# A change to a kernel

A Trainium2 kernel in raw Bass for eight cores. Each change is traced through the code before it is run; then its result is given, and at the end why.

## The inputs

From the reference program:

~~~python
D_MODEL = 1024
BATCH = 16
SEQ = 4096
DEPTH = 4
N_MIXERS = 3
N_CONV_LAYERS = (DEPTH + 2) // 3
N_SG_LAYERS = (DEPTH + 1) // 3
N_MLA_LAYERS = DEPTH // 3
CONV_WIDTH = 31
SG_CHUNK = 128
SG_GROUPS = 8
SG_DIM = D_MODEL
SG_GROUP_DIM = SG_DIM // SG_GROUPS
MLA_HEADS = 8
MLA_NOPE_DIM = 128
MLA_ROPE_DIM = 64
MLA_V_DIM = 128
MLA_QK_DIM = MLA_NOPE_DIM + MLA_ROPE_DIM
MLA_Q_RANK = 384
MLA_KV_RANK = 256
MLA_DOWN_DIM = MLA_Q_RANK + MLA_KV_RANK + MLA_ROPE_DIM
ROPE_THETA = 10000.0
ATTN_BLOCK = 128
D_FF = 4 * D_MODEL
EPS = 1e-6
kernel_name = "interleaved_conv_gmlp_mla_trunk"
def setup_inputs(seed: int = 0) -> dict:
    key = jax.random.key(seed)
    ks = jax.random.split(key, 32)
    f32 = jnp.float32
    res = (2.0 * DEPTH) ** -0.5
    def nrm(k, shape, scale):
        return jax.random.normal(k, shape, f32) * scale
    def gain(k, shape):
        return 1.0 + 0.05 * jax.random.normal(k, shape, f32)
    x = jax.random.normal(ks[0], (BATCH, SEQ, D_MODEL), f32)
    offset = jax.random.randint(ks[1], (BATCH, 1), 0, 1024, dtype=jnp.int32)
    positions = offset + jnp.arange(SEQ, dtype=jnp.int32)[None, :]
    nc, ns, nm = N_CONV_LAYERS, N_SG_LAYERS, N_MLA_LAYERS
    return {
        "x": x,
        "positions": positions,
        "mix_norm": gain(ks[2], (DEPTH, D_MODEL)),
        "conv_w_in": nrm(ks[3], (nc, D_MODEL, 2 * D_MODEL), D_MODEL ** -0.5),
        "conv_b_in": nrm(ks[4], (nc, 2 * D_MODEL), 0.02),
        "conv_dw": nrm(ks[5], (nc, CONV_WIDTH, D_MODEL), CONV_WIDTH ** -0.5),
        "conv_dw_b": nrm(ks[6], (nc, D_MODEL), 0.02),
        "conv_ln_g": gain(ks[7], (nc, D_MODEL)),
        "conv_ln_b": nrm(ks[8], (nc, D_MODEL), 0.02),
        "conv_w_out": nrm(ks[9], (nc, D_MODEL, D_MODEL), D_MODEL ** -0.5 * res),
        "conv_b_out": nrm(ks[10], (nc, D_MODEL), 0.02),
        "sg_w_in": nrm(ks[11], (ns, D_MODEL, 2 * SG_DIM), D_MODEL ** -0.5),
        "sg_b_in": nrm(ks[12], (ns, 2 * SG_DIM), 0.02),
        "sg_ln_g": gain(ks[13], (ns, SG_DIM)),
        "sg_ln_b": nrm(ks[14], (ns, SG_DIM), 0.02),
        "sg_w_spatial": nrm(ks[15], (ns, SG_GROUPS, SG_CHUNK, SG_CHUNK), SG_CHUNK ** -0.5),
        "sg_b_spatial": 1.0 + nrm(ks[16], (ns, SG_GROUPS, SG_CHUNK), 0.1),
        "sg_w_out": nrm(ks[17], (ns, SG_DIM, D_MODEL), SG_DIM ** -0.5 * res),
        "sg_b_out": nrm(ks[18], (ns, D_MODEL), 0.02),
        "mla_w_down": nrm(ks[19], (nm, D_MODEL, MLA_DOWN_DIM), D_MODEL ** -0.5),
        "mla_q_norm": gain(ks[20], (nm, MLA_Q_RANK)),
        "mla_kv_norm": gain(ks[21], (nm, MLA_KV_RANK)),
        "mla_w_uq": nrm(ks[22], (nm, MLA_Q_RANK, MLA_HEADS * MLA_QK_DIM), MLA_Q_RANK ** -0.5),
        "mla_w_ukv": nrm(ks[23], (nm, MLA_KV_RANK, MLA_HEADS * (MLA_NOPE_DIM + MLA_V_DIM)), MLA_KV_RANK ** -0.5),
        "mla_w_out": nrm(ks[24], (nm, MLA_HEADS * MLA_V_DIM, D_MODEL), (MLA_HEADS * MLA_V_DIM) ** -0.5 * res),
        "ffn_norm": gain(ks[25], (DEPTH, D_MODEL)),
        "ffn_w_up": nrm(ks[26], (DEPTH, D_MODEL, D_FF), D_MODEL ** -0.5),
        "ffn_w_down": nrm(ks[27], (DEPTH, D_FF, D_MODEL), D_FF ** -0.5 * res),
        "final_norm": gain(ks[28], (D_MODEL,)),
    }
~~~

## The kernel

This version passes the check below. Parts that the changes do not touch are left out, as marked.

~~~python
import math
import numpy as np
import concourse.bass as bass
import concourse.mybir as mybir
from concourse.bass_utils import run_bass_kernel_spmd
F32 = mybir.dt.float32
BF16 = mybir.dt.bfloat16
I32 = mybir.dt.int32
AF = mybir.ActivationFunctionType
ALU = mybir.AluOpType
D = 1024
DFF = 4096
EPS = 1e-6
# ... lines 14 to 20 stand in the diff
        self.name = name
        self.last_w = []
        self.readers = {}
        self.pend = None
class Eng:
    def __init__(self, name, eng, sem, inorder_self=False):
        self.name = name
        self.eng = eng
        self.sem = sem
        self.n = 0
        self.seen = {}
# ... lines 32 to 35 left out
        self.nins = 0
class DmaQ:
    def __init__(self, E, sems):
        self.E = E
        self.sems = [[s, 0] for s in sems]
        self.k = 0
class FW:
    def __init__(self, nc):
# ... lines 44 to 48 left out
        self.sp = Eng("sp", nc.sync, nc.alloc_semaphore("sem_sp"))
        self.q_sp = DmaQ(self.sp, [nc.alloc_semaphore(f"dsp{i}") for i in range(12)])
        self.q_pool = DmaQ(self.pool, [nc.alloc_semaphore(f"dpl{i}") for i in range(12)])
        self.q_act = DmaQ(self.act, [nc.alloc_semaphore(f"dac{i}") for i in range(6)])
    def _waits(self, E, reads, writes, extra=None, append=False):
        need = {}
        def req(ev):
# ... lines 56 to 58 left out
            if s is E.sem and E.inorder_self:
# ... lines 60 to 76 left out
        for k, (s, v) in need.items():
            if E.seen.get(k, 0) < v:
                E.eng.wait_ge(s, v)
                E.seen[k] = v
                E.nwait += 1
    def op(self, E, fn, reads=(), writes=(), signal=True, app=False):
        self._waits(E, reads, writes, append=app)
        ins = fn()
        E.nins += 1
        for t in reads:
            t.pend = E
            E.pend_r.append(t)
        for t in writes:
            t.pend = E
            E.pend_w.append(t)
        if signal:
            E.n += 1
            ins.then_inc(E.sem, 1)
            ev = (E.sem, E.n)
            k = id(E.sem)
            for t in E.pend_w:
                t.last_w = [o for o in t.last_w if app and o[0] is not E.sem] + [ev]
                t.readers = {}
                t.pend = None
            for t in E.pend_r:
                t.readers[k] = ev
                t.pend = None
            E.pend_r = []
            E.pend_w = []
        return ins
    def dma(self, Q, out_ap, in_ap, reads=(), writes=(), append=False, **kw):
        E = Q.E
        slot = Q.sems[Q.k % len(Q.sems)]
        Q.k += 1
        sem, cnt = slot
        extra = (sem, 16 * cnt) if cnt > 0 else None
        self._waits(E, reads, writes, extra, append=append)
        E.eng.dma_start(out=out_ap, in_=in_ap, **kw).then_inc(sem, 16)
        E.nins += 1
        slot[1] = cnt + 1
        ev = (sem, 16 * (cnt + 1))
        k = id(sem)
        for t in writes:
            if append:
                t.last_w.append(ev)
            else:
                t.last_w = [ev]
                t.readers = {}
# ... lines 125 to 130 stand in the diff
        self.t = ap
        self.lts = lts
        self.esz = esz
    @property
    def all(self):
        return self.lts
    def part(self, e0, n):
        b0, b1 = e0 * self.esz, (e0 + n) * self.esz
        return self.lts[b0 // GB:(b1 + GB - 1) // GB]
class Arena:
    def __init__(self, nc, name, nbytes):
        self.n = nbytes
        self.tt = nc.alloc_sbuf_tensor(name, [128, nbytes // 2], BF16)
        self.lts = [LT(f"{name}.{i}") for i in range((nbytes + GB - 1) // GB)]
    def view(self, off, shape, dt, dims=None):
        esz = 2 if dt == BF16 else 4
        n = 1
        for d_ in shape[1:]:
            n *= d_
        assert off % GB == 0 and off + n * esz <= self.n, (off, n * esz, self.n)
        ap = self.tt[0:shape[0], off // 2:(off + n * esz) // 2]
        if esz == 4:
            ap = ap.bitcast(dt)
        if len(shape) == 3:
            ap = ap.rearrange("p (a b) -> p a b", a=shape[1])
        elif len(shape) == 4:
            ap = ap.rearrange("p (a b c) -> p a b c", a=shape[1], b=shape[2])
        return V(ap, self.lts[off // GB:(off + n * esz + GB - 1) // GB], esz)
class One:
    def __init__(self, t, name):
        self.t = t
        self.lts = [LT(name)]
    @property
    def all(self):
        return self.lts
# ... lines 166 to 169 left out
UNIT = 16384
RING = {"conv": (0, 1, 2), "sg": (0, 1, 2), "mla": (0, 1, 2), "ffn": (0, 1, 2, 3, 4)}
class WMan:
# ... lines 173 to 175 left out
        self.free = [0, 1, 2, 3, 4]
# ... lines 177 to 198 left out
    def release(self, h):
        self.free.append(h[0])
        self.pump()
def build_program(S, NSEQ, layer_kinds):
    assert S % TB == 0 and NSEQ == 2
    NBT = S // TB
# ... lines 205 to 209 left out
    try:
        nc.allow_non_contiguous_dma("weight column slices")
    except Exception:
        pass
    fw = FW(nc)
    PE, ACT, DVE, POOL, SP = fw.pe, fw.act, fw.dve, fw.pool, fw.sp
    nL = len(layer_kinds)
    def din(name, shape, dt=F32):
        return nc.dram_tensor(name, list(shape), dt, kind="ExternalInput").ap()
    def dscr(name, shape, dt):
        return nc.dram_tensor(name, list(shape), dt, kind="Internal").ap()
# ... lines 221 to 231 stand in the diff
    swsT_d = din("sg_wsT", [128, 1024])
    sbs_d = din("sg_bs", [1024])
    mwd_d = din("mla_w_down", [D, 704])
    mwq_d = din("mla_w_uq", [384, 1536])
    mwkv_d = din("mla_w_ukv", [256, 2048])
    mwo_d = din("mla_w_out", [D, D])
    y_d = nc.dram_tensor("y", [NSEQ, D, S], F32, kind="ExternalOutput").ap()
# ... lines 239 to 251 stand in the diff
    UN = Arena(nc, "unit", NU * UNIT)
    MISC = Arena(nc, "misc", 16384)
    KRA = Arena(nc, "krb", 8192)
    lbx = Arena(nc, "lbx", 2048).view(0, [128, 2, TB], BF16)
    Xt = nc.alloc_sbuf_tensor("xt", [128, 2, 8, TB], F32)
    Xl = [[LT(f"x{s}.{c}") for c in range(8)] for s in range(2)]
    Ht = nc.alloc_sbuf_tensor("ht", [128, 2, 8, TB], BF16)
    Hl = [[LT(f"h{s}.{c}") for c in range(8)] for s in range(2)]
# ... lines 260 to 278 stand in the diff
    psb = [One(ps_t[:, i * 512:(i + 1) * 512], f"ps{i}") for i in range(8)]
    ps_k = [0]
    t_k = [0]
    def psum():
        b = psb[ps_k[0] % 6]
        ps_k[0] += 1
        return b
    def tmp():
        b = Tb[t_k[0] % NT]
        t_k[0] += 1
        return b
    bg = []
    def spawn(gen):
        t = Task(gen)
        bg.append(t)
        return t
    def tick():
        for t in list(bg):
            if t.done:
                continue
            try:
                next(t.gen)
            except StopIteration:
                t.done = True
                bg.remove(t)
    def finish(t):
        while not t.done:
            tick()
    def later(fn):
        def g():
            yield
            fn()
        spawn(g())
    def mm(p_ap, p, lhsT, rhs, start, stop, reads, signal):
        fw.op(PE, lambda: nc.tensor.matmul(p_ap, lhsT=lhsT, rhs=rhs, start=start, stop=stop),
              reads=reads, writes=p.all, signal=signal)
    def act(out, in_, func, reads, writes, app=False, **kw):
        fw.op(ACT, lambda: nc.scalar.activation(out=out, in_=in_, func=func, **kw), reads=reads, writes=writes, app=app)
    def tt(out, a, b, op, reads, writes):
        fw.op(DVE, lambda: nc.vector.tensor_tensor(out=out, in0=a, in1=b, op=op), reads=reads, writes=writes)
    def ts(out, a, s1, s2, op0, op1, reads, writes):
        kw = {} if op1 is None else {"op1": op1}
        fw.op(DVE, lambda: nc.vector.tensor_scalar(out=out, in0=a, scalar1=s1, scalar2=s2, op0=op0, **kw),
              reads=reads, writes=writes)
    def stt(out, a, sc, b, op0, op1, reads, writes, app=False):
        fw.op(DVE, lambda: nc.vector.scalar_tensor_tensor(out=out, in0=a, scalar=sc, in1=b, op0=op0, op1=op1),
              reads=reads, writes=writes, app=app)
    def vcopy(out, in_, reads, writes):
        fw.op(DVE, lambda: nc.vector.tensor_copy(out=out, in_=in_), reads=reads, writes=writes)
# ... lines 328 to 350 stand in the diff
        def f(u):
            v = UN.view(u * UNIT, [128, 8, 1024], BF16)
            fw.dma(fw.q_pool, v.t, src2d.rearrange("(k p) n -> p k n", p=128), writes=v.all)
            return v
        return f
    def w_mla_d(u):
        v = UN.view(u * UNIT, [128, 8, 768], BF16)
        src = mwd_d.rearrange("(k p) n -> p k n", p=128)
        fw.dma(fw.q_pool, v.t[:, :, 0:704], src, writes=v.all)
        fw.dma(fw.q_pool, v.t[:, :, 704:736], src[:, :, 672:704], writes=v.all, append=True)
        fw.dma(fw.q_pool, v.t[:, :, 736:768], src[:, :, 640:672], writes=v.all, append=True)
        return v
    def w_mla_q(u):
        v = UN.view(u * UNIT, [128, 3, 8, 256], BF16)
        src = mwq_d.rearrange("(k p) (h e) -> p k h e", p=128, e=192)
        for k in range(3):
            fw.dma(fw.q_pool, v.t[:, k, :, 0:192], src[:, k], writes=v.all, append=(k > 0))
# ... lines 368 to 370 left out
    def w_mla_kv(u):
        v = UN.view(u * UNIT, [128, 2, 2, 1024], BF16)
        src = mwkv_d.rearrange("(k p) (h w e) -> p k w h e", p=128, w=2, e=128)
# ... lines 374 to 378 left out
    def stage_loads(li):
        kind = layer_kinds[li]
        if kind == "conv":
            cj = li // 3
            m = [w_full(cwin_d[cj][:, 0:1024]), w_full(cwin_d[cj][:, 1024:2048]), w_full(cwout_d[cj])]
        elif kind == "sg":
            m = [w_full(swin_d[0][:, 0:1024]), w_full(swin_d[0][:, 1024:2048]), w_full(swout_d[0])]
        else:
            m = [w_mla_d, w_mla_q, w_mla_kv, w_full(mwo_d)]
        up = [w_full(wup_d[li][:, q * 1024:(q + 1) * 1024]) for q in range(4)]
        dn = [w_full(wdn_d[li][q * 1024:(q + 1) * 1024, :]) for q in range(4)]
        return [(kind, m), ("ffn", [up[0], up[1], dn[0], dn[1], up[2], up[3], dn[2], dn[3]])]
    WM = WMan([sg_ for bt in range(NBT) for li in range(nL) for sg_ in stage_loads(li)])
    out_evs = []
    def sqacc(s, c):
        if c == 0:
            act(AR[s].t[:], X(s, c), AF.Square, [Xl[s][c]], AR[s].all)
        else:
# ... lines 397 to 404 stand in the diff
                p.all + [Xl[s][oc]] + vecs.all, [Xl[s][oc]])
        if last:
            sqacc(s, oc)
    FHL = [MISC.view((12 + i) * GB, [128, TB], BF16) for i in range(2)]
    def norm_task(s, gk, done=None):
        yield
        yield
        if done is None:
            hi, lo, hl, ll = H(s, 0), H(s, 1), [Hl[s][0]], [Hl[s][1]]
        else:
            hi, lo, hl, ll = FHL[0].t, FHL[1].t, FHL[0].all, FHL[1].all
        vcopy(hi, AR[s].t[:], AR[s].all, hl)
        tt(lo, AR[s].t[:], hi, ALU.subtract, AR[s].all + hl, ll)
        yield
        yield
        p = psum()
        mm(p.t[:], p, ones.t[:], hi, True, False, ones.all + hl, False)
        mm(p.t[:], p, ones.t[:], lo, False, True, ones.all + ll, True)
        act(AR[s].t[:], p.t[:], AF.Ln, p.all + cst.all, AR[s].all, scale=1.0 / D, bias=cst.t[:, 0:1])
        act(AR[s].t[:], AR[s].t[:], AF.Exp, AR[s].all, AR[s].all, scale=-0.5)
        yield
        for c in range(8):
            if done is None:
                stt(H(s, c), X(s, c), vcol(gk + c), AR[s].t[:], ALU.mult, ALU.mult,
                    [Xl[s][c]] + AR[s].all + vecs.all, [Hl[s][c]])
            else:
                stt(X(s, c), X(s, c), vcol(gk + c), AR[s].t[:], ALU.mult, ALU.mult,
                    [Xl[s][c]] + AR[s].all + vecs.all, [Xl[s][c]])
                done(c)
            if c % 2 == 1:
                yield
# ... lines 436 to 443 left out
    def last_norm(s, bt):
        def store(c):
            out_evs.append(fw.dma(fw.q_sp, y_d[s, c * 128:(c + 1) * 128, bt * TB:(bt + 1) * TB], X(s, c),
                                  reads=[Xl[s][c]]))
# ... lines 448 to 459 left out
    def pre_stats(bt):
        for s in range(2):
# ... lines 462 to 486 left out
            yield
    def pre_apply(s, bt, ready):
        while not ready():
            yield
        bufs = [pre_load(s, 0, bt), pre_load(s, 1, bt)]
        yield
        for c in range(8):
            if c + 2 < 8:
                bufs.append(pre_load(s, c + 2, bt))
            b = bufs[c]
            stt(H(s, c), b.t, vcol(V_MIX + c), RN[s].t, ALU.mult, ALU.mult, b.all + RN[s].all + vecs.all, [Hl[s][c]])
            if c % 2 == 1:
                yield
    nt = [None, None]
    def next_norm(s, li, bt):
        if li < nL:
# ... lines 503 to 518 stand in the diff
        aT = [UN.view((5 + s) * UNIT, [128, 16, TB], BF16) for s in range(2)]
        up_done = [False, False]
        pre = li == nL - 1 and bt + 1 < NBT
        for h in range(2):
            for q in range(2):
                wu = WM.get()
                for s in range(2):
                    if h == 0 and q == 0:
                        finish(nt[s])
                    for fc in range(8):
                        p = psum()
                        for k in range(8):
                            mm(p.t[:], p, wu[1].t[:, k, fc * 128:(fc + 1) * 128], H(s, k), k == 0, k == 7,
                               wu[1].part(k * 1024, 1024) + [Hl[s][k]], k == 7)
                        t = tmp()
# ... lines 534 to 544 left out
            if h == 0 and pre:
                ps_ = spawn(pre_stats(bt + 1))
                nt[0] = spawn(pre_apply(0, bt + 1, lambda: ps_.done and up_done[0]))
                nt[1] = spawn(pre_apply(1, bt + 1, lambda: nt[0].done and up_done[1]))
            wd = [WM.get(), WM.get()]
            for s in range(2):
                for oc in range(8):
                    p = psum()
                    for k in range(16):
                        w = wd[k // 8][1]
                        mm(p.t[:], p, w.t[:, k % 8, oc * 128:(oc + 1) * 128], aT[s].t[:, k, :], k == 0, k == 15,
                           w.part((k % 8) * 1024, 1024) + aT[s].part(k * TB, TB), k == 15)
                    resid(s, oc, p, None, h == 1)
                    tick()
                if h == 1:
                    next_norm(s, li + 1, bt)
            WM.release(wd[0])
# ... lines 562 to 633 stand in the diff
                       wa[1].part(k * 1024, 1024) + [Hl[s][k]], k == 7)
                pg = psum()
                for k in range(8):
                    mm(pg.t[:], pg, wg[1].t[:, k, oc * 128:(oc + 1) * 128], H(s, k), k == 0, k == 7,
# ... lines 638 to 693 stand in the diff
        wu, wv = WM.get(), WM.get()
        uT = [UN.view((3 + s) * UNIT, [128, 8, TB], F32) for s in range(2)]
        vf = UN.view(5 * UNIT, [128, 4, D], F32)
        vn = [UN.view(6 * UNIT + s * 8192, [128, 4, D], BF16) for s in range(2)]
        bv = MISC.view(0, [128, D], F32)
        Bb = MISC.view(4 * GB, [128, 8, 128], F32)
        wsm = MISC.view(8 * GB, [128, 8, 128], BF16)
        fw.dma(fw.q_sp, bv.t, sbv_d.partition_broadcast(128), writes=bv.all)
        wsf = wsm.t.rearrange("p g t -> p (g t)")
        Bf = Bb.t.rearrange("p g t -> p (g t)")
        if bt == 0:
            fw.dma(fw.q_pool, wsf, swsT_d, writes=wsm.all)
            fw.dma(fw.q_sp, Bf, sbs_d.partition_broadcast(128), writes=Bb.all)
            tt(wsm.t, wsm.t, tri.t[:].unsqueeze(1).to_broadcast([128, 8, 128]), ALU.mult, wsm.all + tri.all, wsm.all)
            for hh in range(2):
                p = psum()
# ... lines 710 to 782 left out
        wo = WM.get()
        def hook(oc):
            if oc == 3:
                finish(tb)
                tick()
                tick()
                spart(1)
# ... lines 790 to 793 left out
    def rope_task(s, bt):
# ... lines 795 to 812 left out
        act(CS[s].t[64:128, :], A_.t[64:128, :], AF.Sin, A_.all + vecs.all, CS[s].all,
            scale=vecs.t[64:128, V_ROPE + 1:V_ROPE + 2])
        act(CS[s].t[0:64, :], B_.t[0:64, :], AF.Sin, B_.all + vecs.all, CS[s].all, scale=-1.0,
            bias=vecs.t[0:64, V_ROPE + 2:V_ROPE + 3])
# ... lines 817 to 821 left out
    def mla(li, bt):
# ... lines 823 to 934 left out
        scale = 192.0 ** -0.5
# ... lines 936 to 941 left out
        def qk(ix):
            s, h, pr, first, last, diag = items[ix]
# ... lines 944 to 960 left out
            if not diag:
                pa = ps_t[:, 1024 * (ix % 2):1024 * (ix % 2) + 1024].rearrange("p (b t) -> p b t", b=2)
# ... lines 963 to 987 left out
        def pv(ix):
            s, h, pr, first, last, diag = items[ix]
# ... lines 990 to 1020 left out
        wo = WM.get()
# ... lines 1022 to 1026 left out
        nt[s] = spawn(first_norm(s))
    for bt in range(NBT):
        for li in range(nL):
# ... lines 1030 to 1032 left out
            elif kind == "sg":
                sg(li, bt)
            else:
                mla(li, bt)
            if li + 1 < nL and layer_kinds[li + 1] == "mla":
                rope_t[0] = spawn(rope_both(bt))
            ffn(li, bt)
    while bg:
        tick()
    for (sem, v) in out_evs:
        if SP.seen.get(id(sem), 0) < v:
            nc.sync.wait_ge(sem, v)
            SP.seen[id(sem)] = v
    stats = {e.name: (e.nins, e.nwait) for e in (PE, ACT, DVE, POOL, SP)}
    return nc, stats
def _host_inputs(inp, core, nseq_per_core, S):
# ... lines 1049 to 1070 stand in the diff
    rc[96:128, 1] = 1.0
# ... lines 1072 to 1090 stand in the diff
    m["mla_w_out"] = np.ascontiguousarray(inp["mla_w_out"][0], dtype=f)
    return m
_CACHE = {}
def kernel(**inputs):
    S = inputs["x"].shape[1]
    B = inputs["x"].shape[0]
    nspc = B // NCORES
    key = (S, nspc)
    if key not in _CACHE:
        _CACHE[key] = build_program(S, nspc, ["conv", "sg", "mla", "conv"])[0]
# ... lines 1101 to 1104 stand in the diff
~~~

## The check

Each version is built for the chip and then run in the instruction-level simulator with its race detector on. The run must end, and the outputs must be finite and agree with the reference within bounds. A version can fail by a data race, a semaphore race, a deadlock, NaN or inf, wrong values, a read of memory that it has not written, or a refusal by the build. The simulator fills memory that was never written with NaN and refuses most reads of bytes that still belong to an earlier tile.

## Change 1, to the kernel above

~~~diff
--- before.py
+++ after.py
@@ -14,7 +14,17 @@
 CW = 31
 TB = 512
 NCORES = 8
-V_MIX, V_FFN, V_FIN, V_CONV, V_SG, V_MLA, V_ROPE, NVEC = 0, 32, 64, 72, 216, 248, 253, 256
+NPH = 2
+CG = 128 // NPH
+NG = 1024 // CG
+TP = TB // NPH
+UC = 128 // NPH
+NDL = (CW - 1 + NPH - 1) // NPH + 1
+HALO = NDL - NDL % 2
+VCW = 24 + 3 * NG
+V_MIX, V_FFN, V_FIN, V_CONV = 0, 32, 64, 72
+V_SG = V_CONV + 2 * VCW
+V_MLA, V_ROPE, NVEC = V_SG + 32, V_SG + 37, V_SG + 41
 class LT:
     __slots__ = ("name", "last_w", "readers", "pend")
     def __init__(self, name):
@@ -125,6 +135,27 @@
         for t in reads:
             t.readers[k] = ev
         return ev
+    def dma_many(self, Q, pairs, reads=(), writes=(), append=False):
+        E = Q.E
+        slot = Q.sems[Q.k % len(Q.sems)]
+        Q.k += 1
+        sem, cnt = slot
+        extra = (sem, 16 * cnt) if cnt > 0 else None
+        self._waits(E, reads, writes, extra, append=append)
+        for o_, i_ in pairs:
+            E.eng.dma_start(out=o_, in_=i_).then_inc(sem, 16)
+            E.nins += 1
+        slot[1] = cnt + len(pairs)
+        ev = (sem, 16 * slot[1])
+        for t in writes:
+            if append:
+                t.last_w.append(ev)
+            else:
+                t.last_w = [ev]
+                t.readers = {}
+        for t in reads:
+            t.readers[id(sem)] = ev
+        return ev
 GB = 1024
 class V:
     def __init__(self, ap, lts, esz):
@@ -221,11 +252,12 @@
     x_d = din("x", [NSEQ, D, S])
     pos_d = din("pos", [NSEQ, S], I32)
     vecs_d = din("vecs", [128, NVEC])
+    tix_d = din("tix", [128])
     wup_d = din("ffn_w_up", [4, D, DFF])
     wdn_d = din("ffn_w_down", [4, DFF, D])
     cwin_d = din("conv_w_in", [2, D, 2 * D])
     cwout_d = din("conv_w_out", [2, D, D])
-    cdw_d = din("conv_dwp", [2, 128, 512])
+    cdw_d = din("conv_dwp", [2, NG, 128, NDL * NPH])
     swin_d = din("sg_w_in", [1, D, 2 * D])
     swout_d = din("sg_w_out", [1, D, D])
     sbv_d = din("sg_b_v", [D])
@@ -239,13 +271,13 @@
     kT_scr = dscr("kT_scr", [NSEQ, 8, 128, S], BF16)
     kr_scr = dscr("kr_scr", [NSEQ, 128, S], BF16)
     v_scr = dscr("v_scr", [NSEQ, 8, 128, S], BF16)
-    dg_scr = dscr("dg_scr", [2, 16, 128, 2048], BF16)
+    dg_scr = dscr("dg_scr", [2, NG, 128, NDL * 128], BF16)
     ws_scr = dscr("ws_scr", [128, 1024], BF16)
     sb_scr = dscr("sb_scr", [128, 1024], F32)
     kT_lt = [[LT(f"kT{s}.{c}") for c in range(NBT)] for s in range(NSEQ)]
     v_lt = [[LT(f"v{s}.{c}") for c in range(NBT)] for s in range(NSEQ)]
     kr_lt = [[LT(f"kr{s}.{c}") for c in range(NBT)] for s in range(NSEQ)]
-    dg_lt = [[LT(f"dg{l}.{g}") for g in range(16)] for l in range(2)]
+    dg_lt = [[LT(f"dg{l}.{g}") for g in range(NG)] for l in range(2)]
     ws_lt = [LT("ws")]
     sb_lt = [LT("sb")]
     NU = 7
@@ -260,19 +292,24 @@
     NT = 6
     Tb = [One(nc.alloc_sbuf_tensor(f"tmp{i}", [128, TB], F32), f"tmp{i}") for i in range(NT)]
     AR = [One(nc.alloc_sbuf_tensor(f"rms{s}", [128, TB], F32), f"rms{s}") for s in range(2)]
-    ZH = [[One(nc.alloc_sbuf_tensor(f"zh{l}_{s}", [128, 16, 16], BF16), f"zh{l}_{s}") for s in range(2)] for l in range(2)]
+    ZH = [One(nc.alloc_sbuf_tensor(f"zh{l}", [128, NG, 2, HALO], BF16), f"zh{l}") for l in range(2)]
     st = nc.alloc_sbuf_tensor("st", [128, 64], F32)
     st_l = [[LT("st0")], [LT("st1")]]
     vecs = One(nc.alloc_sbuf_tensor("vecs_sb", [128, NVEC], F32), "vecs")
     ones = One(nc.alloc_sbuf_tensor("ones", [128, 128], BF16), "ones")
     ob = One(nc.alloc_sbuf_tensor("ob", [128, 128], BF16), "ob")
     tri = One(nc.alloc_sbuf_tensor("tri", [128, 128], BF16), "tri")
-    i2 = One(nc.alloc_sbuf_tensor("i2", [128, 64], BF16), "i2")
+    i2 = One(nc.alloc_sbuf_tensor("i2", [128, CG], BF16), "i2")
+    tix = One(nc.alloc_sbuf_tensor("tixs", [128, 128], F32), "tix")
     cst = One(nc.alloc_sbuf_tensor("cst", [128, 4], F32), "cst")
     def X(s, c):
         return Xt[:, s, c, :]
     def H(s, c):
         return Ht[:, s, c, :]
+    def pf(ap):
+        return ap.rearrange("p (f j u) -> p f j u", f=NPH, u=UC)
+    def cf(ap):
+        return ap.rearrange("p (j f u) -> p f j u", f=NPH, u=UC)
     def vcol(k):
         return vecs.t[:, k:k + 1]
     ps_t = nc.alloc_psum_tensor("ps", [128, 4096], F32)
@@ -328,23 +365,20 @@
     idf = tmp()
     idb = tmp()
     idv = idf.t[:, 0:128]
-    idbv = idb.t[:].bitcast(BF16)[:, 0:128]
     fw.op(POOL, lambda: nc.gpsimd.memset(idv, 0.0), writes=idf.all)
     fw.op(POOL, lambda: nc.gpsimd.affine_select(out=idv, in_=idv, pattern=[[-1, 128]], compare_op=ALU.not_equal,
                                                 fill=1.0, base=0, channel_multiplier=1), reads=idf.all, writes=idf.all)
-    tt(i2.t[:], idv[:, 0:64], idv[:, 64:128], ALU.add, idf.all, i2.all)
+    fw.op(DVE, lambda: nc.vector.tensor_reduce(out=idb.t[:, 0:CG], in_=idv.rearrange("p (f c) -> p c f", f=NPH), op=ALU.add,
+                                               axis=mybir.AxisListType.X), reads=idf.all, writes=idb.all)
+    vcopy(i2.t[:], idb.t[:, 0:CG], idb.all, i2.all)
     fw.op(DVE, lambda: nc.vector.memset(ones.t[:], 1.0), writes=ones.all)
     fw.op(DVE, lambda: nc.vector.memset(ob.t[:], 0.0), writes=ob.all)
-    fw.op(DVE, lambda: nc.vector.memset(ob.t[0:64, 0:64], 1.0), writes=ob.all)
-    fw.op(DVE, lambda: nc.vector.memset(ob.t[64:128, 64:128], 1.0), writes=ob.all)
+    for f in range(NPH):
+        fw.op(DVE, lambda: nc.vector.memset(ob.t[CG * f:CG * f + CG, CG * f:CG * f + CG], 1.0), writes=ob.all)
     fw.op(DVE, lambda: nc.vector.memset(cst.t[:, 0:1], EPS), writes=cst.all)
-    idf2 = tmp()
-    idv2 = idf2.t[:, 0:128]
-    fw.op(POOL, lambda: nc.gpsimd.memset(idv2, 1.0), writes=idf2.all)
-    fw.op(POOL, lambda: nc.gpsimd.affine_select(out=idv2, in_=idv2, pattern=[[1, 128]], compare_op=ALU.is_ge,
-                                                fill=0.0, base=0, channel_multiplier=-1), reads=idf2.all, writes=idf2.all)
-    vcopy(tri.t[:], idv2, idf2.all, tri.all)
     fw.dma(fw.q_sp, vecs.t[:], vecs_d, writes=vecs.all)
+    fw.dma(fw.q_sp, tix.t[:], tix_d.partition_broadcast(128), writes=tix.all)
+    ts(tri.t[:], tix.t[:], vecs.t[:, NVEC - 1:NVEC], None, ALU.is_ge, None, tix.all + vecs.all, tri.all)
     def unit(u):
         return UN.view(u * UNIT, [128, UNIT // 2], BF16)
     def w_full(src2d):
@@ -397,8 +431,11 @@
             t = tmp()
             act(t.t[:], X(s, c), AF.Square, [Xl[s][c]], t.all)
             later(lambda: tt(AR[s].t[:], AR[s].t[:], t.t[:], ALU.add, AR[s].all + t.all, AR[s].all))
-    def resid(s, oc, p, bias, last):
-        if bias is None:
+    def resid(s, oc, p, bias, last, phased=False):
+        if phased:
+            stt(cf(X(s, oc)), pf(p.t[:]), vcol(bias + oc), cf(X(s, oc)), ALU.add, ALU.add,
+                p.all + [Xl[s][oc]] + vecs.all, [Xl[s][oc]])
+        elif bias is None:
             tt(X(s, oc), p.t[:], X(s, oc), ALU.add, p.all + [Xl[s][oc]], [Xl[s][oc]])
         else:
             stt(X(s, oc), p.t[:], vcol(bias + oc), X(s, oc), ALU.add, ALU.add,
@@ -503,16 +540,28 @@
             nt[s] = spawn(norm_task(s, V_MIX + 8 * li))
         else:
             spawn(last_norm(s, bt))
-    def proj(s, wo, bias, li, hook=None):
+    def proj(s, wo, bias, li, hook=None, phased=False):
         for oc in range(8):
             p = psum()
             for k in range(8):
                 mm(p.t[:], p, wo[1].t[:, k, oc * 128:(oc + 1) * 128], H(s, k), k == 0, k == 7,
                    wo[1].part(k * 1024, 1024) + [Hl[s][k]], k == 7)
-            resid(s, oc, p, bias, True)
+            resid(s, oc, p, bias, True, phased)
             if hook is not None:
                 hook(oc)
             tick()
+        nt[s] = spawn(norm_task(s, V_FFN + 8 * li))
+    def proj_outer(s, wo, bias, li, hook):
+        for k in range(8):
+            for oc in range(8):
+                p = psb[oc]
+                mm(p.t[:], p, wo[1].t[:, k, oc * 128:(oc + 1) * 128], H(s, k), k == 0, k == 7,
+                   wo[1].part(k * 1024, 1024) + [Hl[s][k]], oc == 7 or k == 7)
+            hook(k)
+        for oc in range(8):
+            resid(s, oc, psb[oc], bias, True, True)
+            tick()
+        ps_k[0] = 0
         nt[s] = spawn(norm_task(s, V_FFN + 8 * li))
     def ffn(li, bt):
         WM.enter()
@@ -562,72 +611,48 @@
             WM.release(wd[1])
     def conv(li, bt):
         cj = li // 3
-        cv = V_CONV + 72 * cj
+        cv = V_CONV + VCW * cj
         WM.enter()
         wa, wg = WM.get(), WM.get()
-        NW2 = 8
-        W2 = [UN.view(3 * UNIT + i * 4096, [128, 32, 64], BF16) for i in range(NW2)]
-        cT = UN.view(5 * UNIT, [128, 8, TB], F32)
-        G = UN.view(6 * UNIT, [128, 16, 272], BF16)
-        cbr = [MISC.view(i * GB, [128, TB], BF16) for i in range(3)]
-        c2r = [MISC.view((3 + i) * GB, [128, TB], BF16) for i in range(3)]
-        wv = MISC.view(6 * GB, [128, 512], F32)
-        if bt == 0:
-            fw.dma(fw.q_sp, wv.t, cdw_d[cj], writes=wv.all)
-        seq = [(s, g) for s in range(2) for g in range(16)]
+        GW = HALO + TP
+        G = UN.view(3 * UNIT, [128, NG, 2, GW], BF16)
+        go = -(-(NG * 2 * GW * 2) // GB) * GB
+        ws_ = -(-(NDL * 256) // GB) * GB
+        NW2 = (2 * UNIT - go) // ws_
+        W2 = [UN.view(3 * UNIT + go + i * ws_, [128, NDL * NPH, CG], BF16) for i in range(NW2)]
+        cT = UN.view(5 * UNIT, [128, NG, 2, TP], F32)
+        Gn = [MISC.view(4 * i * GB, [128, 4, TB], BF16) for i in range(2)]
+        Yt = [MISC.view(2 * i * GB, [128, 2 * NPH, TP], BF16) for i in range(4)]
+        cbr = [MISC.view((8 + i) * GB, [128, TB], BF16) for i in range(3)]
+        c2r = [MISC.view((11 + i) * GB, [128, TB], BF16) for i in range(3)]
+        wv = [MISC.view((14 + i) * GB, [128, NDL * NPH], F32) for i in range(2)]
+        zh = ZH[cj]
         fk = [0]
         def fill():
-            if fk[0] >= len(seq):
+            g = fk[0]
+            if g >= NG:
                 return
-            s, g = seq[fk[0]]
-            w2 = W2[fk[0] % NW2]
+            w2 = W2[g % NW2]
             fk[0] += 1
             flat = w2.t.rearrange("p a b -> p (a b)")
-            if bt == 0 and s == 0:
-                tt(w2.t, i2.t[:].unsqueeze(1).to_broadcast([128, 32, 64]),
-                   wv.t[:, g * 32:(g + 1) * 32].unsqueeze(2).to_broadcast([128, 32, 64]), ALU.mult,
-                   i2.all + wv.all, w2.all)
+            if bt == 0:
+                w_ = wv[g % 2]
+                fw.dma(fw.q_sp, w_.t, cdw_d[cj, g], writes=w_.all)
+                tt(w2.t, i2.t[:].unsqueeze(1).to_broadcast([128, NDL * NPH, CG]),
+                   w_.t.unsqueeze(2).to_broadcast([128, NDL * NPH, CG]), ALU.mult, i2.all + w_.all, w2.all)
                 fw.dma(fw.q_sp, dg_scr[cj, g], flat, reads=w2.all, writes=[dg_lt[cj][g]])
             else:
                 fw.dma(fw.q_sp, flat, dg_scr[cj, g], reads=[dg_lt[cj][g]], writes=w2.all)
+        if bt == 0:
+            fw.op(DVE, lambda: nc.vector.memset(G.t[:, :, :, 0:HALO], 0.0), writes=G.all)
+        else:
+            vcopy(G.t[:, :, :, 0:HALO], zh.t[:], zh.all, G.all)
         for _ in range(NW2):
             fill()
-        uk = [0]
-        def ln_task(s, p1, p2):
-            yield
-            m, r = tmp(), tmp()
-            mv, rv = m.t[:, 0:256], r.t[:, 0:256]
-            ts(mv, p1.t[:, 0:256], 1.0 / D, None, ALU.mult, None, p1.all, m.all)
-            tt(rv, mv, mv, ALU.mult, m.all, r.all)
-            stt(rv, p2.t[:, 0:256], 1.0 / D, rv, ALU.mult, ALU.subtract, p2.all + r.all, r.all)
-            a = AR[s]
-            mr, rs = a.t[:, 0:256], a.t[:, 256:512]
-            act(rs, rv, AF.Ln, r.all + cst.all, a.all, bias=cst.t[:, 0:1])
-            act(rs, rs, AF.Exp, a.all, a.all, scale=-0.5)
-            tt(mr, mv, rs, ALU.mult, m.all + a.all, a.all)
-            yield
-            for oc in range(8):
-                c3 = cT.t[:, oc, :].rearrange("p (i u) -> p i u", i=2)
-                cl = cT.part(oc * TB, TB)
-                tt(c3, c3, rs.unsqueeze(1).to_broadcast([128, 2, 256]), ALU.mult, cl + a.all, cl)
-                tt(c3, c3, mr.unsqueeze(1).to_broadcast([128, 2, 256]), ALU.subtract, cl + a.all, cl)
-                for i in range(2):
-                    g = 2 * oc + i
-                    for po in range(2):
-                        pr = slice(64 * po, 64 * po + 64)
-                        ov = Ht[64 * i:64 * i + 64, s, oc, :].rearrange("p (u two) -> p two u", two=2)[:, po, :]
-                        act(ov, cT.t[pr, oc, i * 256:(i + 1) * 256], AF.Silu, cl + vecs.all, [Hl[s][oc]], app=i + po > 0,
-                            scale=vecs.t[pr, cv + 32 + g:cv + 33 + g], bias=vecs.t[pr, cv + 48 + g:cv + 49 + g])
-                yield
-        lnt = [None, None]
         for s in range(2):
             finish(nt[s])
-            zh = ZH[cj][s]
-            if bt == 0:
-                fw.op(DVE, lambda: nc.vector.memset(G.t[:, :, 0:16], 0.0), writes=G.all)
-            else:
-                vcopy(G.t[:, :, 0:16], zh.t[:], zh.all, G.all)
             for oc in range(8):
+                gn = Gn[oc // 4]
                 pa = psum()
                 for k in range(8):
                     mm(pa.t[:], pa, wa[1].t[:, k, oc * 128:(oc + 1) * 128], H(s, k), k == 0, k == 7,
@@ -638,56 +663,93 @@
                        wg[1].part(k * 1024, 1024) + [Hl[s][k]], k == 7)
                 t = tmp()
                 act(t.t[:], pg.t[:], AF.Sigmoid, pg.all + vecs.all, t.all, bias=vcol(cv + 8 + oc))
-                for i in range(2):
-                    hf = slice(64 * i, 64 * i + 64)
-                    g = 2 * oc + i
-                    for ph in range(2):
-                        a_ = pa.t[hf, :].rearrange("p (u two) -> p two u", two=2)[:, ph, :]
-                        b_ = t.t[hf, :].rearrange("p (u two) -> p two u", two=2)[:, ph, :]
-                        stt(G.t[64 * ph:64 * ph + 64, g, 16:272], a_, vecs.t[hf, cv + oc:cv + oc + 1], b_,
-                            ALU.add, ALU.mult, pa.all + vecs.all + t.all, G.part(g * 272, 272), app=ph > 0)
+                stt(pf(gn.t[:, oc % 4, :]), cf(pa.t[:]), vcol(cv + oc), cf(t.t[:]), ALU.add, ALU.mult,
+                    pa.all + vecs.all + t.all, gn.part((oc % 4) * TB, TB))
+                if oc % 4 == 3:
+                    g0 = (oc - 3) * NPH
+                    dst = G.t[:, g0:g0 + 4 * NPH, s, HALO:GW].rearrange("p (o i) u -> p i o u", i=NPH)
+                    fw.dma_many(fw.q_sp, [(dst[CG * f:CG * f + CG, i], gn.t[CG * i:CG * i + CG, :, f * TP:(f + 1) * TP])
+                                          for f in range(NPH) for i in range(NPH)],
+                                reads=gn.all, writes=G.part(g0 * 2 * GW, 4 * NPH * 2 * GW), append=True)
                 tick()
-            vcopy(zh.t[:], G.t[:, :, 256:272], G.all, zh.all)
-            if s == 1:
-                WM.release(wa)
-                WM.release(wg)
-            p1, p2 = psb[6], psb[7]
-            def stats(oc, cb, c2):
-                for i in range(2):
-                    f, l = (oc == 0 and i == 0), (oc == 7 and i == 1)
-                    mm(p1.t[:, 0:256], p1, ob.t[:], cb.t[:, i * 256:(i + 1) * 256], f, l, ob.all + cb.all, i == 1)
-                    mm(p2.t[:, 0:256], p2, ob.t[:], c2.t[:, i * 256:(i + 1) * 256], f, l, ob.all + c2.all, i == 1)
-            for oc in range(8):
-                p = psum()
-                for i in range(2):
-                    g = 2 * oc + i
-                    w2 = W2[uk[0] % NW2]
-                    uk[0] += 1
-                    wm = w2.t.rearrange("p a b -> p (a b)")
-                    for dl in range(16):
-                        mm(p.t[:, i * 256:(i + 1) * 256], p, wm[:, dl * 128:(dl + 1) * 128],
-                           G.t[:, g, 16 - dl:272 - dl], dl == 0, dl == 15,
-                           w2.all + G.part(g * 272, 272), dl == 15)
-                    fill()
-                cl = cT.part(oc * TB, TB)
-                cb, c2 = cbr[oc % 3], c2r[oc % 3]
-                for i in range(2):
-                    g = 2 * oc + i
-                    act(cT.t[:, oc, i * 256:(i + 1) * 256], p.t[:, i * 256:(i + 1) * 256], AF.Identity,
-                        p.all + vecs.all, cl, app=i > 0, bias=vcol(cv + 16 + g))
-                act(c2.t, cT.t[:, oc, :], AF.Square, cl, c2.all)
-                vcopy(cb.t, cT.t[:, oc, :], cl, cb.all)
-                if oc == 7:
-                    tick()
-                    stats(7, cb, c2)
-                else:
-                    later(lambda oc=oc, cb=cb, c2=c2: stats(oc, cb, c2))
-                    tick()
-            lnt[s] = spawn(ln_task(s, p1, p2))
+        WM.release(wa)
+        WM.release(wg)
+        p1, p2 = psb[6], psb[7]
+        NS = 2 * TP
+        GP = TB // NS
+        def stats(gp, cb, c2):
+            for i in range(GP):
+                f, l = (gp == 0 and i == 0), (gp == NG // GP - 1 and i == GP - 1)
+                mm(p1.t[:, 0:NS], p1, ob.t[:], cb.t[:, i * NS:(i + 1) * NS], f, l, ob.all + cb.all, i == GP - 1)
+                mm(p2.t[:, 0:NS], p2, ob.t[:], c2.t[:, i * NS:(i + 1) * NS], f, l, ob.all + c2.all, i == GP - 1)
+        for gp in range(NG // GP):
+            p = psum()
+            for i in range(GP):
+                g = GP * gp + i
+                w2 = W2[g % NW2]
+                wm = w2.t.rearrange("p a b -> p (a b)")
+                po = p.t[:, i * NS:(i + 1) * NS].rearrange("p (s u) -> p s u", s=2)
+                for dl in range(NDL):
+                    mm(po, p, wm[:, dl * 128:(dl + 1) * 128], G.t[:, g, :, HALO - dl:GW - dl], dl == 0, dl == NDL - 1,
+                       w2.all + G.part(g * 2 * GW, 2 * GW), dl == NDL - 1)
+                fill()
+            cl = cT.part(gp * TB, TB)
+            cb, c2 = cbr[gp % 3], c2r[gp % 3]
+            cw_ = cT.t[:, GP * gp:GP * gp + GP].rearrange("p g s u -> p (g s u)")
+            for i in range(GP):
+                g = GP * gp + i
+                ts(cw_[:, i * NS:(i + 1) * NS], p.t[:, i * NS:(i + 1) * NS], vcol(cv + 16 + g), None, ALU.add, None,
+                   p.all + vecs.all, cl)
+            act(c2.t, cw_, AF.Square, cl, c2.all)
+            vcopy(cb.t, cw_, cl, cb.all)
+            if gp == NG // GP - 1:
+                tick()
+                stats(gp, cb, c2)
+            else:
+                later(lambda gp=gp, cb=cb, c2=c2: stats(gp, cb, c2))
+                tick()
+        vcopy(zh.t[:], G.t[:, :, :, TP:GW], G.all, zh.all)
         wo = WM.get()
-        for s in range(2):
-            finish(lnt[s])
-            proj(s, wo, cv + 64, li)
+        def ln_task():
+            m, r = tmp(), tmp()
+            mv, rv = m.t[:, 0:NS], r.t[:, 0:NS]
+            ts(mv, p1.t[:, 0:NS], 1.0 / D, None, ALU.mult, None, p1.all, m.all)
+            tt(rv, mv, mv, ALU.mult, m.all, r.all)
+            stt(rv, p2.t[:, 0:NS], 1.0 / D, rv, ALU.mult, ALU.subtract, p2.all + r.all, r.all)
+            rs, mr = AR[0].t[:, 0:NS], AR[1].t[:, 0:NS]
+            act(rs, rv, AF.Ln, r.all + cst.all, AR[0].all, bias=cst.t[:, 0:1])
+            act(rs, rs, AF.Exp, AR[0].all, AR[0].all, scale=-0.5)
+            tt(mr, mv, rs, ALU.mult, m.all + AR[0].all, AR[1].all)
+            n2 = 2 * NPH
+            yk = 0
+            for s in range(2):
+                rb = rs[:, s * TP:(s + 1) * TP].unsqueeze(1).to_broadcast([128, n2, TP])
+                mb = mr[:, s * TP:(s + 1) * TP].unsqueeze(1).to_broadcast([128, n2, TP])
+                for q in range(4):
+                    g0 = q * n2
+                    c3 = cT.t[:, g0:g0 + n2, s, :]
+                    cl = cT.part(g0 * 2 * TP, n2 * 2 * TP)
+                    yt = Yt[yk % 4]
+                    yk += 1
+                    tt(c3, c3, rb, ALU.mult, cl + AR[0].all, cl)
+                    tt(c3, c3, mb, ALU.subtract, cl + AR[1].all, cl)
+                    for i in range(n2):
+                        g = g0 + i
+                        act(yt.t[:, i, :], c3[:, i, :], AF.Silu, cl + vecs.all, yt.all, app=i > 0,
+                            scale=vcol(cv + 16 + NG + g), bias=vcol(cv + 16 + 2 * NG + g))
+                    src = yt.t.rearrange("p (o i) u -> p i o u", i=NPH)
+                    fw.dma_many(fw.q_sp, [(Ht[CG * i:CG * i + CG, s, 2 * q:2 * q + 2, f * TP:(f + 1) * TP],
+                                           src[CG * f:CG * f + CG, i]) for f in range(NPH) for i in range(NPH)],
+                                reads=yt.all, writes=[Hl[s][2 * q], Hl[s][2 * q + 1]])
+                    yield
+        ln = ln_task()
+        for _ in range(4):
+            next(ln)
+        def hook(k):
+            if k % 2 == 1:
+                next(ln)
+        proj_outer(0, wo, cv + 16 + 3 * NG, li, hook)
+        proj(1, wo, cv + 16 + 3 * NG, li, phased=True)
         WM.release(wo)
     def sg(li, bt):
         WM.enter()
@@ -1049,22 +1111,27 @@
     f = np.float32
     b0 = core * nseq_per_core
     m = {}
-    m["x"] = np.ascontiguousarray(np.asarray(inp["x"][b0:b0 + nseq_per_core, :S], dtype=f).transpose(0, 2, 1))
-    m["pos"] = np.ascontiguousarray(inp["positions"][b0:b0 + nseq_per_core, :S]).astype(np.int32)
+    x_ = np.asarray(inp["x"][b0:b0 + nseq_per_core, :S], dtype=f)
+    m["x"] = np.ascontiguousarray(x_.reshape(-1, S // 128, UC, NPH, D).transpose(0, 4, 1, 3, 2)).reshape(-1, D, S)
+    p_ = np.asarray(inp["positions"][b0:b0 + nseq_per_core, :S]).astype(np.int32)
+    m["pos"] = np.ascontiguousarray(p_.reshape(-1, S // 128, UC, NPH).transpose(0, 1, 3, 2)).reshape(-1, S)
+    order = (np.arange(UC)[None, :] * NPH + np.arange(NPH)[:, None]).reshape(128)
+    m["tix"] = order.astype(f)
     for k in ("ffn_w_up", "ffn_w_down", "conv_w_in", "conv_w_out", "sg_w_in", "sg_w_out"):
         m[k] = np.ascontiguousarray(inp[k], dtype=f)
     def fm(v):
         return np.asarray(v, dtype=f).reshape(-1, 128).T
     def fp(v):
-        w = np.asarray(v, dtype=f).reshape(16, 64).T
-        return np.concatenate([w, w], axis=0)
+        w = np.asarray(v, dtype=f).reshape(NG, CG).T
+        return np.concatenate([w] * NPH, axis=0)
     cols = [fm(inp["mix_norm"][l]) for l in range(4)] + [fm(inp["ffn_norm"][l]) for l in range(4)] + [fm(inp["final_norm"])]
     for l in range(2):
         cols += [fm(inp["conv_b_in"][l]), fp(inp["conv_dw_b"][l]), fp(inp["conv_ln_g"][l]), fp(inp["conv_ln_b"][l]),
                  fm(inp["conv_b_out"][l])]
     cols += [fm(inp["sg_b_in"][0][:D]), fm(inp["sg_ln_g"][0]), fm(inp["sg_ln_b"][0]), fm(inp["sg_b_out"][0])]
     cols += [fm(inp["mla_q_norm"][0]), fm(inp["mla_kv_norm"][0])]
-    rc = np.zeros((128, 3), f)
+    rc = np.zeros((128, 4), f)
+    rc[:, 3] = order
     invf = (10000.0 ** (-(np.arange(0, 64, 2, dtype=np.float32) / np.float32(64)))).astype(f)
     rc[:, 0] = np.concatenate([invf, invf, invf, invf])
     rc[64:96, 1] = -1.0
@@ -1072,19 +1139,20 @@
     rc[:, 2] = np.float32(math.pi / 2)
     cols.append(rc)
     m["vecs"] = np.ascontiguousarray(np.concatenate(cols, axis=1), dtype=f)
-    dwp = np.zeros((2, 2, 64, 16, 16, 2), f)
+    dwp = np.zeros((2, NG, NPH, CG, NDL, NPH), f)
     for l in range(2):
-        w = np.asarray(inp["conv_dw"][l], dtype=f).reshape(CW, 16, 64)
-        for pi in range(2):
-            for po in range(2):
-                for dl in range(16):
-                    j = 2 * dl + po - pi
+        w = np.asarray(inp["conv_dw"][l], dtype=f).reshape(CW, NG, CG)
+        for pi in range(NPH):
+            for po in range(NPH):
+                for dl in range(NDL):
+                    j = NPH * dl + po - pi
                     if 0 <= j < CW:
-                        dwp[l, pi, :, :, dl, po] = w[CW - 1 - j].T
-    m["conv_dwp"] = dwp.reshape(2, 128, 512)
+                        dwp[l, :, pi, :, dl, po] = w[CW - 1 - j]
+    m["conv_dwp"] = dwp.reshape(2, NG, 128, NDL * NPH)
     m["sg_b_v"] = np.ascontiguousarray(inp["sg_b_in"][0][D:], dtype=f)
-    m["sg_wsT"] = np.ascontiguousarray(np.asarray(inp["sg_w_spatial"][0], dtype=f).transpose(2, 0, 1).reshape(128, 1024))
-    m["sg_bs"] = np.ascontiguousarray(inp["sg_b_spatial"][0], dtype=f).reshape(-1)
+    ws_ = np.asarray(inp["sg_w_spatial"][0], dtype=f)[:, order][:, :, order]
+    m["sg_wsT"] = np.ascontiguousarray(ws_.transpose(2, 0, 1)).reshape(128, 1024)
+    m["sg_bs"] = np.ascontiguousarray(np.asarray(inp["sg_b_spatial"][0], dtype=f)[:, order]).reshape(-1)
     m["mla_w_down"] = np.ascontiguousarray(inp["mla_w_down"][0], dtype=f)
     m["mla_w_uq"] = np.ascontiguousarray(inp["mla_w_uq"][0], dtype=f)
     m["mla_w_ukv"] = np.ascontiguousarray(inp["mla_w_ukv"][0], dtype=f)
@@ -1101,4 +1169,5 @@
     nc = _CACHE[key]
     in_maps = [_host_inputs(inputs, c, nspc, S) for c in range(NCORES)]
     res = run_bass_kernel_spmd(nc, in_maps, core_ids=list(range(NCORES)))
-    return np.concatenate([np.asarray(r["y"], dtype=np.float32).transpose(0, 2, 1) for r in res.results], axis=0)
+    ys = [np.asarray(r["y"], dtype=np.float32).reshape(nspc, D, S // 128, NPH, UC).transpose(0, 2, 4, 3, 1) for r in res.results]
+    return np.concatenate([y.reshape(nspc, S, D) for y in ys], axis=0)
~~~

### Trace

1. The diff, in order.
 - Constants: NPH=2, CG=64, NG=16, TP=256, UC=64, NDL=16, HALO=16, VCW=72; vector columns re-derived, NVEC 257.
 - `dma_many`: several DMAs on one slot semaphore.
 - DRAM: `tix` added; `conv_dwp` reshaped, `dg_scr` written in NG and NDL.
 - SBUF: `ZH` merged per layer, `tix` added, `i2` by CG; helpers `pf`, `cf`.
 - Setup: `i2` by `tensor_reduce`, `tri` by comparing token indices.
 - `resid` and `proj` gain `phased`; `proj_outer` uses all eight PSUM banks.
 - `conv` rewritten: G in units 3-4, three W2 slots, cT in units 5-6, MISC split again, SBUF-to-SBUF DMAs.
 - Host: tokens permuted inside each 128-chunk; weights, positions and output follow.

2. Constants. NDL=(30+1)//2+1=16 and HALO=16. V_SG=72+144=216, V_MLA=248, V_ROPE=253, all as before. Host columns: 72+2·72+32+5+4=257=NVEC. Inside conv: 16 `b_in`, 16 `dw_b`, 16 gains, 16 biases, 8 `b_out`, which gives offsets +16, +32, +48, +64; `cv + 16 + 3 * NG` is +64. The counts agree.

3. `dma_many` semaphore. Can a wait pass on part of the increments? With count c, SP first waits for 16c, then issues four DMAs of +16, and the event is 16(c+4). The Trainium skill's DMA page warns that two DMAs in flight on one semaphore can satisfy an intermediate value. Here the only new value ever waited for is the full sum, 64 on a fresh slot, so all four must land. The next user of the slot waits for that sum through `extra`. Closed.

4. G layout. [128,16,2,272] bf16 is 17408 bytes, 17 GB-blocks. `go`=17408, `ws_`=4096, NW2=(32768-17408)//4096=3; the last W2 ends at 29696. cT is 16·2·256·4=32768 bytes, exactly units 5-6. Weights keep ring 0,1,2. Closed by the view assertion and these sums.

5. Append writes to G. The memset or halo copy writes `G.all` on DVE without append, so it takes the older readers; the DMA uses `append=True`. The body of `_waits` is partly left out, so suppose append skips `last_w`. Is SP then unordered against older readers of unit 3? The DMA has `reads=gn.all`, whose last writer is the DVE `stt`, later on the DVE counter than the halo write. Waiting for that count covers the halo write, which waited for the old readers. Closed by `reads=gn.all` even under that assumption. PE later reads `G.part`, whose `last_w` holds the appended events.

6. G data. At oc=3, g0=0; at oc=7, g0=8. `dst[64f:64f+64, i]` has shape [64,4,256], as has `gn.t[64i:64i+64, :, f*256:...]`. Channel 128(oc)+64i+c lands in group 2oc+i, partition 64f+c. The four pairs for each g0 and s fill columns 16..271. `gn` is rewritten for s=1 only after its DMA reader event. No byte stays unwritten.

7. Convolution. For dl=0 the moving slice is 16:272, for dl=15 it is 1:257. Output time 2u+po takes input 2(u-dl)+pi, lag 2dl+po-pi, which is the host's `j`. `w2` column dl·128+po·64+c matches `dwp`'s last axes. NS=512 and GP=1, so one group fills one bank; there is no shared zero region. Saved halo 256:272 is the last 16 per phase.

8. W2 ring. Fills 0,1,2 precede; after g=0's matmuls fill 3 takes slot 0; after g=12 comes the last fill, 15, and from g=13 on the call returns. `dg_lt` orders the bt>0 reload, and `wv[g % 2]` is guarded by its blocks. Each wait names an instruction traced earlier, so no cycle forms.

9. Stats. At gp=0 the deferred call only reaches its yield; the tick of gp=1 runs stats(0). At gp=15 the tick runs stats(14), then stats(15) closes the group. Three `cb`/`c2` slots suffice. Banks 6 and 7 each hold one group of 512 columns.

10. MISC. Gn and Yt take 0..8 GB, cbr 8..10, c2r 11..13, wv 14..15. `FHL` is at 12 and 13: can a final norm still be between writing `hi` and its matmul when c2r[1] is written? `norm_task` writes `hi` on its third step and issues the matmul on its fifth; sixteen GLU ticks precede gp=0. The wrapper around it is partly left out, but its own waits would have to take about a dozen ticks or more. Overlap with `pre_load` buffers rests on left-out lines; `pre_apply` becomes eligible during the last ffn, whose down half has sixteen ticks, about enough for both tasks. Nothing printed shows a clash.

11. `ln_task`. Eight yields exist: four `next(ln)` cover s=0, and hooks at k=1,3,5,7 cover s=1, so no StopIteration arises. rs and mr sit in AR[0] and AR[1]; the last use is traced in the k=7 hook, before `resid` lets `sqacc` overwrite AR[0]. The source [64,2,256] matches `Ht[64i.., s, 2q:2q+2, ...]`; H(0,k) is read after those DMA events.

12. `proj_outer`. Bank 6 or 7 could be overwritten before the statistics are read, but the first `next(ln)` traces both reads, and matmuls writing `p.all` take them as readers. For k<7 the signal at oc=7 settles all eight pending banks; at k=7 every one signals. No tick occurs in the k loop. In the evacuation loop background work could call `psum()`, but both norm tasks are finished and the deferred squares use DVE only. Each bank has its own group, so one `start` clears no other's bits.

13. Operands. `cf(X)` and `pf(p)` have three free dimensions, with one PSUM input beside one from SBUF, which the Trainium skill's PSUM page allows. PSUM writes come only from PE. The `dma_many` DMAs touch SBUF only, with partitions in dim 0.

14. Order of tokens. `order[64f+u]`=2u+f. `tri[p,t]` is tix[t]≥order[p], the old t≥s under permutation, and `tix` and `vecs` are loaded before it. x, pos, spatial weights on both axes, spatial bias and the inverse on y agree. Chunk order is unchanged, so block-level masks survive. `i2` is the folded identity, reduced in fp32.

15. Space. Arenas 141312, X and H 49152, tmp 12288, rms 4096, ZH 2048, st 256, vecs 1028, ones/ob/tri 768, i2 128, tix 512, cst 16: 211604 bytes against about 208 KiB. Growth is 516 bytes and ZH is unchanged in sum. Padding adds little. It fits on the printed allocations; an unseen allocation is the residual doubt.

16. No fault was found. The riskiest new access is the appended DMA into G, closed by `reads=gn.all`, which carries the DVE order; next is reuse of banks 6 and 7, closed by the statistics reads traced in the first `next(ln)`. The forecast is that the version runs to the end with right values.

Verdict before the run: it passes the check (chance of passing: 86 in 100).

### Result

The version was refused by the build.

~~~text
AssertionError: scalar_tensor_tensor: in0 lowers to [[4096, 128], [64, 2], [128, 4], [1, 64]], which has 3 free dimensions of more than one element; the compiler back end takes at most two besides the partition dimension (contiguous dimensions merge: slice or rearrange the operand so that they do, or issue one scalar_tensor_tensor per outer index) (the compiler back end: "ScalarTensorTensor instruction requires 2D or 3D inputs")
  line 666, in conv: stt(pf(gn.t[:, oc % 4, :]), cf(pa.t[:]), vcol(cv + oc), cf(t.t[:]), ALU.add, ALU.mult,
  line 361, in stt: fw.op(DVE, lambda: nc.vector.scalar_tensor_tensor(out=out, in0=a, scalar=sc, in1=b, op0=op0, op1=op1),
  line 94, in op: ins = fn()
  line 361, in <lambda>: fw.op(DVE, lambda: nc.vector.scalar_tensor_tensor(out=out, in0=a, scalar=sc, in1=b, op0=op0, op1=op1),
~~~

## Trying a fix

The build rejects `in0` of the `stt` in `conv`. `cf(pa.t[:])` views 512 columns as `p f j u`: phase step 64 count 2, chunk step 128 count 4, step 1 count 64. No neighbouring pair merges, since 4 chunks of 128 do not make the phase step 64 and 64 elements of step 1 do not make the chunk step 128. That leaves three free dimensions where two are allowed; `pf` alone is contiguous and merges. Step 13 counted three but tested only the memories. The change's new `stt` over whole `cf` views set this off. The phased branch of `resid` repeats the slip: `cf(X(s, oc))` is both input and output. A repair can give each instruction one phase, leaving [128, 4] and [1, 64]. Looping over `f` at both calls keeps layouts, values and the later DMAs unchanged.

~~~diff
--- before.py
+++ after.py
@@ -434,6 +434,7 @@
     def resid(s, oc, p, bias, last, phased=False):
         if phased:
-            stt(cf(X(s, oc)), pf(p.t[:]), vcol(bias + oc), cf(X(s, oc)), ALU.add, ALU.add,
-                p.all + [Xl[s][oc]] + vecs.all, [Xl[s][oc]])
+            for f in range(NPH):
+                stt(cf(X(s, oc))[:, f], pf(p.t[:])[:, f], vcol(bias + oc), cf(X(s, oc))[:, f], ALU.add, ALU.add,
+                    p.all + [Xl[s][oc]] + vecs.all, [Xl[s][oc]])
         elif bias is None:
             tt(X(s, oc), p.t[:], X(s, oc), ALU.add, p.all + [Xl[s][oc]], [Xl[s][oc]])
@@ -664,6 +665,7 @@
                 t = tmp()
                 act(t.t[:], pg.t[:], AF.Sigmoid, pg.all + vecs.all, t.all, bias=vcol(cv + 8 + oc))
-                stt(pf(gn.t[:, oc % 4, :]), cf(pa.t[:]), vcol(cv + oc), cf(t.t[:]), ALU.add, ALU.mult,
-                    pa.all + vecs.all + t.all, gn.part((oc % 4) * TB, TB))
+                for f in range(NPH):
+                    stt(pf(gn.t[:, oc % 4, :])[:, f], cf(pa.t[:])[:, f], vcol(cv + oc), cf(t.t[:])[:, f], ALU.add, ALU.mult,
+                        pa.all + vecs.all + t.all, gn.part((oc % 4) * TB, TB))
                 if oc % 4 == 3:
                     g0 = (oc - 3) * NPH
~~~

Every operand of both loops now has at most two free dimensions, and the two phases together cover all 512 columns once. Each instruction signals, so readers of `gn` and `X` wait for the second count, which includes the first; no memory is added. The remaining risk is a fault hidden behind this refusal, in the new SBUF-to-SBUF DMAs, the split of MISC or the space total. The traced sums speak against one, so a pass is likely. Chance of passing: 77 in 100.

The patched version passed the check.

The run confirms that the build accepts both loops and that the outputs agree; the patched version was not run on a chip. The patch cures the fault for the check. One phase per instruction is not the only form that fits: one chunk `j` per instruction would also leave at most two free dimensions. The patch adds one instruction per tile: each product and each phased residual is now two, and the second likely waits for the first, since both write the same tracked blocks without `app`. The message names only the call in `conv`; that `resid` would be refused too is inferred from the same rule, and no run tested its hunk alone.

## Why change 1 failed

The rule that decides the case is the back end's limit on `scalar_tensor_tensor`, quoted in the message: dimensions are counted after contiguous neighbours merge, so a view that reads one contiguous run in memory order costs one dimension, however it is split. Before the change, the gated product took one phase per instruction with `[:, ph, :]`, and `resid` used flat `X(s, oc)`. Neither kept a dimension for the phase.

On a chip. The build refuses this version, so no program exists and nothing reaches a chip.

The trace in hindsight. Step 13 went wrong. It says that `cf(X)` and `pf(p)` "have three free dimensions" and then closes on a different rule, one PSUM input beside one from SBUF. It assumed that three free dimensions suit this instruction and never worked out steps and counts. By the count that this rule uses, it is also wrong about `pf(p)`: `p (f j u) -> p f j u` keeps memory order and merges to one run.

The call that failed, `stt(pf(gn.t[:, oc % 4, :]), cf(pa.t[:]), ...)`, was not tested for operand shape in any step. Step 6 followed only where its data goes and when `gn` is rewritten. Step 16's forecast that the version runs to the end was false as a result. The older phase reads fixed one phase with `[:, ph, :]` before `stt`, which left a single strided dimension. That removed selection was the sign that the new operands needed a dimension count. The patched version brings such a selection back as `[:, f]`.

To carry over. When a change hands a strided or permuted view to `scalar_tensor_tensor`, write each operand's step and count, drop dimensions of one element, merge only neighbours where the inner count times the inner step makes the outer step, and check that at most two free dimensions remain.
